# A change to a kernel

A Trainium2 kernel in raw Bass for eight cores. Each change is traced through the code before it is run; then its result is given, and at the end why.

## The inputs

From the reference program:

~~~python
D_MODEL = 1024
BATCH = 8
SEQ = 2048
DEPTH = 1
N_ATTN_HEADS = 8
HEAD_DIM = 64
D_ATTN = N_ATTN_HEADS * HEAD_DIM
D_POOL = D_MODEL - D_ATTN
POOL_WINDOWS = (2, 4, 8, 16)
N_POOL_GROUPS = len(POOL_WINDOWS)
POOL_GROUP_DIM = D_POOL // N_POOL_GROUPS
D_MIX = D_ATTN + D_POOL
D_IN_PROJ = 3 * D_ATTN + D_POOL
MOBA_BLOCK = 256
MOBA_TOPK = 3
Q_CHUNK = 128
ROPE_THETA = 10000.0
D_FF = ((8 * D_MODEL // 3 + 127) // 128) * 128
CONV_WIDTH = 3
RMS_EPS = 1e-6
NEG_INF = -1e30
kernel_name = "hybrid_moba_pool_convffn_layer"
def setup_inputs(seed: int = 0) -> dict:
    key = jax.random.key(seed)
    ks = jax.random.split(key, 16)
    f32 = jnp.float32
    def nrm(k, shape, scale):
        return jax.random.normal(k, shape, f32) * scale
    return {
        "x": nrm(ks[0], (BATCH, SEQ, D_MODEL), 1.0),
        "norm_mix_pre": 1.0 + nrm(ks[1], (DEPTH, D_MODEL), 0.05),
        "w_in": nrm(ks[2], (DEPTH, D_MODEL, D_IN_PROJ), D_MODEL ** -0.5),
        "w_pool": nrm(ks[3], (DEPTH, N_POOL_GROUPS, POOL_GROUP_DIM, POOL_GROUP_DIM), POOL_GROUP_DIM ** -0.5),
        "b_pool": nrm(ks[4], (DEPTH, D_POOL), 0.01),
        "pool_scale": 1.0 + nrm(ks[5], (DEPTH, D_POOL), 0.1),
        "w_out": nrm(ks[6], (DEPTH, D_MIX, D_MODEL), D_MIX ** -0.5),
        "norm_mix_post": 1.0 + nrm(ks[7], (DEPTH, D_MODEL), 0.05),
        "norm_ffn_pre": 1.0 + nrm(ks[8], (DEPTH, D_MODEL), 0.05),
        "w_up": nrm(ks[9], (DEPTH, D_MODEL, 2 * D_FF), D_MODEL ** -0.5),
        "conv_w": nrm(ks[10], (DEPTH, CONV_WIDTH, 1, 2 * D_FF), CONV_WIDTH ** -0.5),
        "conv_b": nrm(ks[11], (DEPTH, 2 * D_FF), 0.01),
        "w_down": nrm(ks[12], (DEPTH, D_FF, D_MODEL), D_FF ** -0.5),
        "norm_ffn_post": 1.0 + nrm(ks[13], (DEPTH, D_MODEL), 0.05),
    }
~~~

## The kernel

This version passes the check below. Parts that the changes do not touch are left out, as marked.

~~~python
import heapq
import numpy as np
from contextlib import ExitStack
import concourse.bass as bass
import concourse.mybir as mybir
from concourse.bass_utils import run_bass_kernel_spmd
from concourse.alu_op_type import AluOpType as ALU
F32 = mybir.dt.float32
BF16 = mybir.dt.bfloat16
AF = mybir.ActivationFunctionType
AX = mybir.AxisListType
S = 2048
D = 1024
NT = 16
NG = 4
H = 8
DH = 64
DFF = 2816
NPAIR = 22
NEG = -30000.0
EPS = 1e-6
SCALE = DH ** -0.5
COMPUTE = ("pe", "act", "dve", "pool")
P_ATT, P_PREP, P_SEC1, P_FFN = 0, 1000000, 2000000, 3000000
class Buf:
    def __init__(self, excl=False):
        self.w = []
        self.r = []
        self.pw = []
        self.excl = excl
    def rd(self):
        return self.w + self.r if self.excl else list(self.w)
    def wr_new(self):
        deps = self.r + self.w
        self.pw = deps
        self.w = []
        self.r = []
        return list(deps)
    def wr_more(self):
        return list(self.pw)
    def all(self):
        return self.r + self.w
class Sched:
    LAT = {("act", "pe"): 0.145, ("dve", "pe"): 0.145, ("pool", "pe"): 0.145, ("pe", "act"): 0.3, ("pe", "dve"): 0.272,
           ("act", "dve"): 0.102, ("act", "pool"): 0.15, ("dve", "act"): 0.093, ("dve", "pool"): 0.143,
           ("pool", "act"): 0.147, ("pool", "dve"): 0.102, ("act", "act"): 0.087, ("dve", "dve"): 0.104,
           ("pool", "pool"): 0.148}
    RATE = 300000.0
    CAST = 230000.0
    def __init__(self, nc, st):
        self.nc = nc
        self.st = st
        self.streams = {e: [] for e in COMPUTE + ("sp",)}
        self.sems = {e: st.enter_context(nc.semaphore("s_" + e)) for e in COMPUTE}
        self.dsem = {}
        self.order = 0
        self.base = 0
    def _collect(self, eng, rd, wr, wp, deps):
        ds = list(deps)
        for b in rd:
            ds += b.rd()
        for b in wr:
            ds += b.wr_new()
        for b in wp:
            ds += b.wr_more()
            if eng == "pe":
                ds += [h for h in b.w if h["eng"] == "pe"]
        return ds
    def _add(self, o, raw, rd, wr, wp, prio=None):
        seen = set()
        o["raw"] = [d for d in raw if id(d) not in seen and not seen.add(id(d))]
        o["idx"] = self.order
        o["prio"] = self.base + self.order if prio is None else prio
        self.order += 1
        self.streams[o["eng"]].append(o)
        for b in rd:
            b.r.append(o)
        for b in list(wr) + list(wp):
            b.w.append(o)
        return o
    @staticmethod
    def cost(eng, n, kind):
        if eng == "pe":
            return max(n, 60) / 2400.0 + 0.0025, n / 2400.0
        if eng == "act":
            occ = 0.051 + n / 1200.0
            if kind == "acc":
# ... lines 88 to 105 left out
        return 0.06, 0.06
    def op(self, eng, fn, rd=(), wr=(), wp=(), deps=(), n=512, kind=None):
        raw = self._collect(eng, rd, wr, wp, deps)
        occ, dur = self.cost(eng, n, kind)
        o = dict(fn=fn, kind="op", sig=False, seq=0, eng=eng, cost=occ, dur=dur)
        return self._add(o, raw, rd, wr, wp)
    def dma(self, queue, key, pairs, rd=(), wr=(), wp=(), deps=(), nbytes=524288, cast=False, prio=None):
        raw = self._collect(queue, rd, wr, wp, deps)
        if key not in self.dsem:
            self.dsem[key] = [self.st.enter_context(self.nc.semaphore("d_" + key)), 0]
        o = dict(kind="dma", key=key, sig=False, seq=0, eng=queue, ndma=len(pairs), nbytes=nbytes, cast=cast,
                 fn=lambda e: [e.dma_start(out=o_, in_=i_) for (o_, i_) in pairs],
                 cost=(0.62 if queue == "pool" else 0.45) * len(pairs))
        return self._add(o, raw, rd, wr, wp, prio)
    def schedule(self):
        ops = [o for s in self.streams.values() for o in s]
# ... lines 122 to 124 left out
        for o in ops:
            for d in o["raw"]:
                users[id(d)].append(o)
            remaining[id(o)] = len(o["raw"])
            ready[id(o)] = 0.0
# ... lines 130 to 138 left out
        for _ in range(len(ops)):
# ... lines 140 to 150 left out
            t, _, e = best
            while wait[e] and wait[e][0][0] <= t + 1e-9:
                c = heapq.heappop(wait[e])
                heapq.heappush(avail[e], c[1:])
# ... lines 155 to 162 left out
            self.est = max(self.est, fin)
            out[e].append(o)
            for u in users[id(o)]:
                if o["kind"] == "dma":
# ... lines 167 to 179 left out
    def emit(self, block):
        self.schedule()
        for e, s in self.streams.items():
            for o in s:
                best = {}
                o["deps"] = []
                for d in o["raw"]:
                    if d["kind"] == "dma":
                        o["deps"].append(d)
                    elif not (d["eng"] == "pe" and e == "pe"):
                        if d["eng"] not in best or best[d["eng"]]["pos"] < d["pos"]:
                            best[d["eng"]] = d
                for d in best.values():
                    d["sig"] = True
                    o["deps"].append(d)
        keyq = {}
        for e, s in self.streams.items():
# ... lines 197 to 228 left out
        block.gpsimd(make("pool"))
        block.scalar(make("act"))
        block.vector(make("dve"))
        block.tensor(make("pe"))
LAST = {}
def build():
    nc = bass.Bass("TRN2", target_bir_lowering=False)
    def din(name, shape):
        return nc.dram_tensor(name, list(shape), F32, kind="ExternalInput").ap()
# ... lines 238 to 254 left out
    out_d = nc.dram_tensor("out", [S, D], F32, kind="ExternalOutput").ap()
    x1_d = nc.dram_tensor("x1s", [S, D], F32, kind="Internal").ap()
    with ExitStack() as st:
        MEM = st.enter_context(nc.sbuf_tensor("MEM", [128, 53184], F32))
        top = [0]
        def carve(n):
            a = top[0]
            top[0] += n
            assert top[0] <= 53184, top[0]
            return a
        def f32v(a, n):
            return MEM[:, a:a + n]
        def b16v(a, n):
            return MEM[:, a:a + n].bitcast(BF16)
        aWIN, aKT, aQT, aVA, aHY = carve(8192), carve(8192), carve(4096), carve(6144), carve(8192)
        aXS, aXN, aRP, aST, aGP, aPL, aPT = carve(4096), carve(1024), carve(4096), carve(1536), carve(1024), carve(2816), carve(2048)
        wqk = [b16v(aWIN + i * 1024, 1024).rearrange("p (c n) -> p c n", c=8) for i in range(4)]
        wvu = [b16v(aWIN + 4096 + i * 2048, 2048).rearrange("p (c n) -> p c n", c=8) for i in range(2)]
# ... lines 273 to 276 left out
        KT = [b16v(aKT + i * 2048, 2048).rearrange("p (h n) -> p h n", h=8) for i in range(4)]
        wst = [f32v(a, 2048).rearrange("p (c n) -> p c n", c=8) for a in (aKT + 2048, aKT + 4096, aKT + 6144, aQT + 2048)]
        QT = [b16v(aQT + i * 2048, 2048).rearrange("p (h n) -> p h n", h=8) for i in range(2)]
        gbuf = [b16v(aQT + i * 512 if i < 4 else (aKT + (i - 4) * 512 if i < 20 else aQT + 2048 + (i - 20) * 512), 512)
                for i in range(NPAIR)]
        VA = b16v(aVA, 6144).rearrange("p (t r n) -> p t r n", t=NT, r=4)
        wd = [b16v(aVA + c * 512 if c < 12 else aWIN + (c - 12) * 512, 512) for c in range(NPAIR)]
        HY = b16v(aHY, 8192).rearrange("p (c n) -> p c n", c=8)
# ... lines 285 to 289 left out
        stg = [[b16v(aST + i * 512 + s * 256, 256) for s in range(2)] for i in range(3)]
        tden = [f32v(aGP + i * 512, 512) for i in range(2)]
        g_fpost = f32v(aGP, 1024)
        poolA = b16v(aPL, 768).rearrange("p (a g n) -> p a g n", a=3, g=4)
        wpool = b16v(aPL + 768, 256).rearrange("p (g n) -> p g n", g=4)
        uring = b16v(aPL + 1024, 1280).rearrange("p (t n) -> p t n", t=5)
        diffs = [b16v(aPL + 2304 + i * 256, 256) for i in range(2)]
        PT = [b16v(aPT + i * 256, 256) for i in range(4)]
# ... lines 298 to 316 left out
        MBT = MEM[0:64, aGM:aGM + 256].bitcast(BF16)
        aT8 = carve(256)
        top8 = f32v(aT8, 256).rearrange("p (a j) -> p a j", j=8)
        MB = b16v(carve(128), 128)
# ... lines 321 to 323 left out
        corr = f32v(aHL + 88, 88).rearrange("p (c k) -> p c k", c=44)
        PS = [st.enter_context(nc.psum_tensor("ps%d" % i, [128, 1024], F32)) for i in range(4)]
        bk = [PS[i // 2][:, (i % 2) * 512:(i % 2) * 512 + 512] for i in range(8)]
        bkh = [b.bitcast(BF16) for b in bk]
        bank = [Buf(excl=True) for _ in range(8)]
        block = st.enter_context(nc.Block())
        sc = Sched(nc, st)
        op, dma = sc.op, sc.dma
        B = {}
        def buf(name):
            if name not in B:
                B[name] = Buf()
            return B[name]
        def W(first, b):
            return dict(wr=[b]) if first else dict(wp=[b])
        sc.base = P_PREP
        dma("act", "c0", [(gcol, gcol_d)], wr=[buf("gcol")], nbytes=4096)
        dma("act", "c1", [(mk, mk_d), (colp, colp_d), (hm, hm_d)], wr=[buf("c1")], nbytes=60000)
        dma("pool", "cst", [(cst, idtri_d)], wr=[buf("cst")], nbytes=131072, cast=True)
        op("pool", lambda e: e.memset(mhalf, -0.5), wr=[buf("mhalf")], n=1, kind="set")
        op("dve", lambda e: e.memset(MEM[64:72, aQT:aQT + 2048], 0.0), wr=[buf("QTm0")], n=1950)
        ones = float(np.array([0x3F803F80], np.uint32).view(np.float32)[0])
        def va_ones(half, deps=()):
            op("dve", lambda e: e.memset(MEM[:, aVA + 3072 * half:aVA + 3072 * half + 3072].rearrange(
                "p (a n) -> p a n", n=96)[:, :, 32:64], ones), wr=[buf("VAones%d" % half)], deps=deps, n=1024)
        va_ones(0)
        op("dve", lambda e: e.memset(kmD, 0.0), wr=[buf("kmD")], n=128)
        def load_x(tt, deps=()):
            s = tt % 4
            dma("sp", "fx%d" % s, [(xs[s], x_d[tt * 128:(tt + 1) * 128, :])], wr=[buf("xs%d" % s)], deps=deps)
        def load_rope(G, deps=()):
            s = G % 2
            dma("sp", "rp%d" % s, [(rpt[s], rope_d[G])], wr=[buf("rp%d" % s)], deps=deps)
        xsrc = {}
        for tt in range(NT):
            xsrc[tt] = (xs[tt % 4], buf("xs%d" % (tt % 4)))
        for i in range(3):
            xsrc[4 + i] = (f32v(aVA + 3072 + 1024 * i, 1024), buf("x%d" % (4 + i)))
        def first_x(tt):
            return dma("sp", "xf%d" % tt, [(xsrc[tt][0], x_d[tt * 128:(tt + 1) * 128, :])], wr=[xsrc[tt][1]])
        WCH = [("qk", i) for i in range(4)] + [("vu", i) for i in range(4)]
        def load_w(n):
            kind, i = WCH[n]
            src = w_qk_d[i] if kind == "qk" else w_vu_d[i]
            dma("sp", "ws%d" % (n % 4), [(wst[n % 4], src)], wr=[buf("ws%d" % (n % 4))], nbytes=1048576)
        def cast_w(n):
            kind, i = WCH[n]
            st_, sb = wst[n % 4], buf("ws%d" % (n % 4))
            for c in range(8):
                dst = wqk[i][:, c, :] if kind == "qk" else wvu[i // 2][:, c, (i % 2) * 256:(i % 2) * 256 + 256]
                db = buf("wqk%d" % i) if kind == "qk" else buf("wvu%d" % (i // 2))
                first = c == 0 and (kind == "qk" or i % 2 == 0)
                if c % 2 == 0:
                    op("dve", lambda e, c=c, dst=dst: e.tensor_scalar(out=dst, in0=st_[:, c, :], scalar1=gcol[:, c:c + 1],
                                                                      scalar2=None, op0=ALU.mult),
                       rd=[sb, buf("gcol")], n=300, kind="x2", **W(first, db))
                else:
                    op("act", lambda e, c=c, dst=dst: e.activation(out=dst, in_=st_[:, c, :], func=AF.Copy,
                                                                   scale=gcol[:, c:c + 1]),
                       rd=[sb, buf("gcol")], n=256, kind="sb", **W(first, db))
        for tt in range(4):
            first_x(tt)
        load_w(0)
        dma("sp", "rp0", [(rpt[0], rope_d[0])], wr=[buf("rp0")])
        for n in range(1, 4):
            load_w(n)
        for tt in range(4, 7):
            first_x(tt)
        dma("sp", "rp1", [(rpt[1], rope_d[1])], wr=[buf("rp1")])
        dma("pool", "c2", [(poolA, poolA_d), (wpool, w_pool_d.rearrange("g i o -> i g o"))], wr=[buf("poolc")],
            nbytes=1048576, cast=True)
        def rsqrt(i, tt):
            v, y, s = rv[i][:, tt:tt + 1], rs[i][:, tt:tt + 1], sq[i][:, tt:tt + 1]
            op("pool", lambda e: e.tensor_scalar(out=v, in0=s, scalar1=1.0 / D, scalar2=EPS, op0=ALU.mult, op1=ALU.add),
               rd=[buf("sq%d_%d" % (i, tt))], wr=[buf("rv%d_%d" % (i, tt))], kind="one")
            op("pool", lambda e: e.tensor_tensor(out=y, in0=v, in1=mhalf, op=ALU.pow),
               rd=[buf("rv%d_%d" % (i, tt)), buf("mhalf")], wr=[buf("rs%d_%d" % (i, tt))], kind="pow")
            return buf("rs%d_%d" % (i, tt))
        hT_b = [buf("hT%d" % t) for t in range(NT)]
        yT_b = [buf("yT%d" % g) for g in range(NG)]
        hT2_b = [buf("hT2_%d" % t) for t in range(NT)]
        VA_b = [buf("VA%d" % t) for t in range(NT)]
        class Ring:
            def __init__(self, ids):
                self.ids = ids
                self.n = 0
            def get(self):
                i = self.ids[self.n % len(self.ids)]
                self.n += 1
                return i
        ring = Ring(list(range(8)))
        nstg = [0]
        def prep_norm(tt, evac):
            xa, xab = xsrc[tt]
            xb = buf("xn%d" % (tt % 2))
            op("act", lambda e: e.activation(out=xn[tt % 2], in_=xa, func=AF.Square, accum_out=sq[0][:, tt:tt + 1]),
               rd=[xab], wr=[xb, buf("sq0_%d" % tt)], n=1024, kind="acc")
            rb = rsqrt(0, tt)
            op("dve", lambda e: e.tensor_scalar(out=xn[tt % 2], in0=xa, scalar1=rs[0][:, tt:tt + 1], scalar2=None, op0=ALU.mult),
               rd=[xab, rb], wr=[xb], n=1024, kind="x2")
            transposes(tt, xb, hT_b[tt], evac, ring.get())
        def transposes(tt, xb, dst_b, evac, b):
            for c in range(8):
                op("pe", lambda e, c=c: e.transpose(out=bkh[b][:, c * 128:(c + 1) * 128],
                                                    in_=xn[tt % 2][:, c * 128:(c + 1) * 128], identity=ident),
                   rd=[xb, buf("cst")], n=128, **W(c == 0, bank[b]))
            op(evac, lambda e: (e.copy if evac == "act" else e.tensor_copy)(
                out=HY[:, :, tt * 128:(tt + 1) * 128], in_=bkh[b].rearrange("p (c n) -> p c n", c=8)),
               rd=[bank[b]], wr=[dst_b], n=1024, kind=None if evac == "act" else "x2")
        def qk_unit(G, kind, hg):
            wi = (0 if kind == "k" else 2) + hg
            bb = [ring.get(), ring.get()]
            for s in range(2):
                for c in range(8):
                    op("pe", lambda e, c=c, s=s: e.matmul(bk[bb[s]], lhsT=wqk[wi][:, c, s * 128:(s + 1) * 128],
                                                          rhs=HY[:, c, G * 512:(G + 1) * 512], start=(c == 0), stop=(c == 7)),
                       rd=[buf("wqk%d" % wi)] + hT_b[4 * G:4 * G + 4], **W(c == 0, bank[bb[s]]))
            rb = buf("rp%d" % (G % 2))
            t_b = [buf("rt%d" % i) for i in range(4)]
            for i, (s, a) in enumerate(((0, 0), (0, 1), (1, 1), (1, 0))):
                op("dve", lambda e, i=i, s=s, a=a: e.tensor_tensor(out=rtmp[i], in0=bk[bb[s]], in1=rpt[G % 2][:, a, :],
                                                                  op=ALU.mult),
                   rd=[bank[bb[s]], rb], wr=[t_b[i]])
            k_ = nstg[0] % 3
            nstg[0] += 1
            sb_ = [buf("stg%d_%d" % (k_, s)) for s in range(2)]
            op("pool", lambda e: e.tensor_tensor(out=stg[k_][0], in0=rtmp[0], in1=rtmp[2], op=ALU.subtract),
               rd=[t_b[0], t_b[2]], wr=[sb_[0]])
            op("pool", lambda e: e.tensor_tensor(out=stg[k_][1], in0=rtmp[3], in1=rtmp[1], op=ALU.add),
               rd=[t_b[1], t_b[3]], wr=[sb_[1]])
            if kind == "k":
                dst, db = KT[G], buf("KT%d_%d" % (G, hg))
                alias = buf("ws%d" % (G - 1)).all() if G else []
            else:
                dst, db = QT[G % 2], buf("QT%d_%d" % (G % 2, hg))
                alias = buf("ws3").all() if G == 1 else []
            for s in range(2):
                dma("pool" if G == 0 else "sp", "sg%d%d_%d" % (G == 0, k_, s), [(dst[32 * s:32 * s + 32, 4 * hg:4 * hg + 4, :], stg[k_][s])],
                    rd=[sb_[s]], deps=alias, nbytes=131072, **W(s == 0, db))
            if kind == "k":
                for s in range(2):
                    op("dve", lambda e, s=s: e.tensor_reduce(out=ksum[:, s, :], in_=stg[k_][s].rearrange("p (j n) -> p j n", j=2),
                                                             axis=AX.X, op=ALU.add),
                       rd=[sb_[s]], wr=[buf("ksum%d" % s)])
                    op("dve", lambda e, s=s: e.tensor_tensor(
                        out=kmD[:, hg, s, :, 2 * G:2 * G + 2], in0=ksum[:, s, :].unsqueeze(1).to_broadcast([128, 4, 2]),
                        in1=hm.unsqueeze(2).to_broadcast([128, 4, 2]), op=ALU.mult),
                       rd=[buf("ksum%d" % s), buf("c1")], wp=[buf("kmD")], n=8)
            return k_
        def gating(G, ks):
            b = ring.get()
            g_v = bk[b][:, 0:256]
            first = [True]
            for i in range(4):
                for hg in range(2):
                    for s in range(2):
                        op("pe", lambda e, i=i, hg=hg, s=s: e.matmul(
                            g_v[:, i * 64 + hg * 32:i * 64 + hg * 32 + 32], lhsT=stg[ks[hg]][s][:, i * 128:(i + 1) * 128],
                            rhs=kmD[:, hg, s, :, :].rearrange("p h j -> p (h j)"), start=(s == 0), stop=(s == 1)),
                           rd=[buf("stg%d_%d" % (ks[hg], s)), buf("kmD")], n=64, **W(first[0], bank[b]))
                        first[0] = False
            def tab(a):
                return mk[:, a, 2 * G:2 * G + 2, :].unsqueeze(2).to_broadcast([128, 2, 16, 8])
            def v4(ap):
                return ap.rearrange("p (q r j) -> p q r j", q=2, r=16)
            gmb, tpb = buf("gm"), buf("top8")
            op("dve", lambda e: e.tensor_tensor(out=v4(gm), in0=v4(g_v), in1=tab(0), op=ALU.add),
               rd=[bank[b], buf("c1")], wr=[gmb], n=256)
            for r in range(32):
                op("dve", lambda e, r=r: e.max(out=top8[:, r, :], in_=gm[:, r * 8:(r + 1) * 8]),
                   rd=[gmb], n=8, **W(r == 0, tpb))
            gm3 = gm.rearrange("p (a j) -> p a j", j=8)
            op("dve", lambda e: e.tensor_tensor(out=gm3, in0=gm3, in1=top8[:, :, 2:3].to_broadcast([128, 32, 8]), op=ALU.is_ge),
               rd=[tpb], wr=[gmb], n=256)
            op("dve", lambda e: e.tensor_tensor(out=v4(gm), in0=v4(gm), in1=tab(1), op=ALU.mult), rd=[buf("c1")], wr=[gmb], n=256)
            for q in range(2):
                op("dve", lambda e, q=q: e.tensor_tensor(
                    out=MB[:, q * 128:(q + 1) * 128].rearrange("p (i j h) -> p i h j", i=2, h=8),
                    in0=gm[:, q * 128:(q + 1) * 128].rearrange("p (i h j) -> p i h j", i=2, h=8),
                    in1=mk[:, 2, 2 * G + q, :].unsqueeze(1).unsqueeze(1).to_broadcast([128, 2, 8, 8]), op=ALU.add),
                   rd=[gmb, buf("c1")], n=128, **W(q == 0, buf("MB")))
            mT = bkh[b][0:64, 512:1024]
            for i in range(4):
                op("pe", lambda e, i=i: e.transpose(out=mT[:, i * 128:(i + 1) * 128], in_=MB[:, i * 64:(i + 1) * 64],
                                                    identity=ident),
                   rd=[buf("MB"), buf("cst")], n=128, **W(i == 0, bank[b]))
            op("dve", lambda e: e.tensor_copy(out=MBT, in_=mT), rd=[bank[b]], wr=[gmb])
            dma("sp", "mbt", [(QT[G % 2][64:72, :, :], MBT)], rd=[gmb],
                wr=[buf("QTm%d" % (G % 2))], nbytes=60000)
        def vu1(tt, s):
            b = ring.get()
            for c in range(8):
                op("pe", lambda e, c=c: e.matmul(bk[b], lhsT=HY[:, c, tt * 128:(tt + 1) * 128], rhs=wvu[s][:, c, :],
                                                 start=(c == 0), stop=(c == 7)),
                   rd=[buf("wvu%d" % s), hT_b[tt]], **W(c == 0, bank[b]))
            if s == 0:
                for r in range(2):
                    op("act", lambda e, r=r: e.copy(
                        out=VA[:, tt, :, 128 * r:128 * r + 64],
                        in_=bk[b].rearrange("p (r two n) -> p r two n", two=2, n=64)[:, :, r, :]),
                       rd=[bank[b]], n=256, **W(r == 0, VA_b[tt]))
            else:
                op("act", lambda e: e.copy(out=uring[:, tt % 5, :], in_=bk[b]), rd=[bank[b]], wr=[buf("ur%d" % (tt % 5))])
        def pool_mix(G):
            yT_b[G].r = sum([hT_b[4 * G + i].all() for i in range(4)], [])
            for g in range(4):
                b = [ring.get(), ring.get()]
                for i in range(4):
                    tt = 4 * G + i
                    op("pe", lambda e, g=g, i=i, tt=tt, b=b: e.matmul(
                        bk[b[0]][:, i * 128:(i + 1) * 128], lhsT=uring[:, tt % 5, g * 128:(g + 1) * 128],
                        rhs=poolA[:, 2 if tt == 0 else 0, g, :], start=True, stop=(tt == 0)),
                       rd=[buf("ur%d" % (tt % 5)), buf("poolc")], n=128, **W(i == 0, bank[b[0]]))
                    if tt > 0:
                        op("pe", lambda e, g=g, i=i, tt=tt, b=b: e.matmul(
                            bk[b[0]][:, i * 128:(i + 1) * 128], lhsT=uring[:, (tt - 1) % 5, g * 128:(g + 1) * 128],
                            rhs=poolA[:, 1, g, :], start=False, stop=True),
                           rd=[buf("ur%d" % ((tt - 1) % 5)), buf("poolc")], wp=[bank[b[0]]], n=128)
                df = diffs[g % 2]
                op("act", lambda e, df=df, b=b: e.copy(out=df, in_=bk[b[0]]), rd=[bank[b[0]]], wr=[buf("df%d" % (g % 2))])
                op("pe", lambda e, g=g, df=df, b=b: e.matmul(bk[b[1]], lhsT=wpool[:, g, :], rhs=df, start=True, stop=True),
                   rd=[buf("df%d" % (g % 2)), buf("poolc")], wr=[bank[b[1]]])
                op("dve", lambda e, g=g, b=b: e.tensor_scalar(
                    out=HY[:, 4 + g, G * 512:(G + 1) * 512], in0=bk[b[1]], scalar1=colp[:, g:g + 1],
                    scalar2=colp[:, 4 + g:5 + g], op0=ALU.add, op1=ALU.mult),
                   rd=[bank[b[1]], buf("c1")], **W(g == 0, yT_b[G]))
        def attn(G):
            nkt = 4 * G + 4
            its = [(h, kt) for h in range(H) for kt in range(nkt)]
            N = len(its)
            def qk(n):
                h, kt = its[n]
                nd = kt - 4 * G
                c0 = max(0, nd) * 128
                b = n % 2
                op("pe", lambda e: e.matmul(bk[b][:, c0:512], lhsT=KT[kt // 4][0:72, h, (kt % 4) * 128:(kt % 4) * 128 + 128],
                                            rhs=QT[G % 2][0:72, h, c0:512], start=True, stop=(nd < 0)),
                   rd=[buf("KT%d_%d" % (kt // 4, h // 4)), buf("QT%d_%d" % (G % 2, h // 4)), buf("QTm%d" % (G % 2)),
                       buf("KTind%d" % (kt // 4))], wr=[bank[b]], n=512 - c0)
                if nd >= 0:
                    op("pe", lambda e: e.matmul(bk[b][:, c0:c0 + 128], lhsT=ident, rhs=tri, start=False, stop=True),
                       rd=[buf("cst")], wp=[bank[b]], n=128)
            qk(0)
            qk(1)
            for n in range(N):
                h, kt = its[n]
                c0 = max(0, kt - 4 * G) * 128
                b, p = n % 2, n % 4
                pb = 2 + h % 2
                op("act", lambda e, c0=c0, b=b, p=p: e.activation(out=PT[p][:, c0:512], in_=bk[b][:, c0:512], func=AF.Exp,
                                                                  scale=SCALE),
                   rd=[bank[b]], wr=[buf("PT%d" % p)], n=512 - c0)
                op("pe", lambda e, h=h, kt=kt, c0=c0, p=p, pb=pb: e.matmul(
                    bk[pb][:, c0:512], lhsT=VA[:, kt, h // 2, 64 * (h % 2):64 * (h % 2) + 128], rhs=PT[p][:, c0:512],
                    start=(kt == 0), stop=(kt == nkt - 1)),
                   rd=[buf("PT%d" % p), VA_b[kt], buf("VAones%d" % (kt // 8))], n=512 - c0, **W(kt == 0, bank[pb]))
                if n + 2 < N:
                    qk(n + 2)
                if kt == nkt - 1:
                    r = h % 2
                    v0, d0 = 64 * r, 64 * (1 - r)
                    tb, rcb, rib = buf("tden%d" % r), buf("rec%d" % r), buf("rinv%d" % r)
                    op("dve", lambda e, pb=pb, r=r, d0=d0: e.transpose(out=tden[r][d0:d0 + 64, :], in_=bk[pb][d0:d0 + 64, :]),
                       rd=[bank[pb]], wr=[tb])
                    op("dve", lambda e, r=r, v0=v0, d0=d0: e.reciprocal(
                        out=rec[v0:v0 + 64, r, :], in_=tden[r][d0:d0 + 64, :].rearrange("p (b k) -> p b k", k=32)[:, :, 0]),
                       rd=[tb], wr=[rcb], n=16, kind="x8")
                    op("dve", lambda e, r=r, v0=v0: e.transpose(
                        out=rinv[r][v0:v0 + 64, :], in_=rec[v0:v0 + 64, r, :].unsqueeze(2).to_broadcast([64, 16, 32])),
                       rd=[rcb], wr=[rib])
                    op("dve", lambda e, h=h, pb=pb, r=r, v0=v0: e.tensor_tensor(
                        out=HY[v0:v0 + 64, h // 2, G * 512:(G + 1) * 512], in0=bk[pb][v0:v0 + 64, :],
                        in1=rinv[r][v0:v0 + 64, :], op=ALU.mult),
                       rd=[bank[pb], rib], wp=[yT_b[G]])
        x1w = [None] * NT
        bulk = []
        def pair_rd(p):
            return [bank[2 * p], bank[2 * p + 1]]
        def sec1(tt):
            G, s, p = tt // 4, tt % 4, 2 + tt % 2
            load_x(tt)
            for dh in range(2):
                for c in range(8):
                    op("pe", lambda e, c=c, dh=dh: e.matmul(
                        PS[p][:, dh * 512:(dh + 1) * 512], lhsT=HY[:, c, tt * 128:(tt + 1) * 128],
                        rhs=w_out_sb[:, c, dh * 512:(dh + 1) * 512], start=(c == 0), stop=(c == 7)),
                       rd=[yT_b[G], buf("w_out%d" % dh)], **W(c == 0, bank[2 * p + dh]))
            xb, nb, xsb = buf("xn%d" % (tt % 2)), buf("n1a%d" % (tt % 2)), buf("xs%d" % s)
            op("act", lambda e: e.activation(out=xn[tt % 2], in_=PS[p][:, :], func=AF.Square, accum_out=sq[1][:, tt:tt + 1]),
               rd=pair_rd(p), wr=[xb, buf("sq1_%d" % tt)], n=1024, kind="acc")
            rb = rsqrt(1, tt)
# ... lines 615 to 619 left out
            x1w[tt] = dma("sp", "x1w%d" % s, [(x1_d[tt * 128:(tt + 1) * 128, :], xs[s])], rd=[xsb])
            op("act", lambda e: e.activation(out=xn[tt % 2], in_=xs[s], func=AF.Square, accum_out=sq[2][:, tt:tt + 1]),
               rd=[xsb], wr=[xb, buf("sq2_%d" % tt)], n=1024, kind="acc")
            rb2 = rsqrt(2, tt)
# ... lines 624 to 631 left out
        def load_wu(n):
            s = n % 4
            dma("pool", "wu%d" % s, [(wu[s], w_up_d[n % NPAIR])], wr=[buf("wu%d" % s)], deps=wu_alias[s] if n < 4 else (),
                nbytes=1048576, cast=True)
        def up_section(g, pairs, alias_tA, alias_g):
            prev = [None]
            halo_al = union(["c1"])
            for p in range(NPAIR):
                n = g * NPAIR + p
                ws = n % 4
                for half in range(2):
# ... lines 643 to 646 left out
                    for c in range(8):
                        for tb in range(2):
                            op("pe", lambda e, c=c, half=half, pr=pr, ws=ws, tb=tb: e.matmul(
# ... lines 650 to 652 left out
                               rd=[buf("wu%d" % ws)] + hT2_b[8 * g + 4 * tb:8 * g + 4 * tb + 4],
                               **W(c == 0, bank[2 * pr + tb]))
                    pb = pair_rd(pr)
                    op("act", lambda e, pr=pr, ch=ch, ts=ts: e.activation(
                        out=tA[ts], in_=PS[pr][:, :], func=AF.Identity, scale=cwb[:, ch, 2:3], bias=cwb[:, ch, 3:4]),
                       rd=pb + [buf("cwb")], wr=[tA_b[ts]], deps=alias_tA if u < 4 else (), n=1024, kind="ptr")
# ... lines 659 to 673 left out
                if g == 0:
                    load_wd(p, buf("wu%d" % ws).pw[-1:])
                def fin(n=n, p=p):
                    tg, tv = (2 * n) % 4, (2 * n + 1) % 4
                    op("act", lambda e: e.activation(out=tA[tg], in_=tA[tg], func=AF.Silu), rd=[tA_b[tg]], wr=[tA_b[tg]],
                       n=1024, kind="sb")
                    op("pool", lambda e: e.tensor_tensor(out=gbuf[p], in0=tA[tg], in1=tA[tv], op=ALU.mult),
                       rd=[tA_b[tg], tA_b[tv]], wr=[g_b[p]], deps=alias_g(p) if g == 0 else (), n=1024)
                if prev[0] is not None:
                    prev[0]()
                prev[0] = fin
            prev[0]()
        outs = []
        def down(g):
            for i in range(8):
                tt = 8 * g + i
                p, s = i % 4, tt % 4
                xsb = buf("xs%d" % s)
                dma("sp", "x%d" % s, [(xs[s], x1_d[tt * 128:(tt + 1) * 128, :])], wr=[xsb], deps=[x1w[tt]])
                order = [(dh, c) for c in range(NPAIR) for dh in range(2)] if i == 0 else \
                    [(dh, c) for dh in range(2) for c in range(NPAIR)]
                for dh, c in order:
                    op("pe", lambda e, c=c, dh=dh, i=i, p=p: e.matmul(
                        bk[2 * p + dh], lhsT=gbuf[c][:, i * 128:(i + 1) * 128], rhs=wd[c][:, dh * 512:(dh + 1) * 512],
                        start=(c == 0), stop=(c == NPAIR - 1)),
                       rd=[g_b[c], buf("wd%d" % c)], **W(c == 0, bank[2 * p + dh]))
                nb = buf("n1b%d" % (tt % 2))
                op("act", lambda e, p=p, tt=tt: e.activation(out=n1b[tt % 2], in_=PS[p][:, :], func=AF.Square,
                                                             accum_out=sq[0][:, tt:tt + 1]),
                   rd=pair_rd(p), wr=[nb, buf("sq0_%d" % tt)], deps=n1_alias, n=1024, kind="acc")
                rb = rsqrt(0, tt)
                op("dve", lambda e, p=p, tt=tt: e.scalar_tensor_tensor(
                    out=n1b[tt % 2], in0=PS[p][:, :], scalar=rs[0][:, tt:tt + 1], in1=g_fpost, op0=ALU.mult, op1=ALU.mult),
                   rd=pair_rd(p) + [rb, buf("g3")], wr=[nb], n=1024)
                op("dve", lambda e, tt=tt, s=s: e.tensor_tensor(out=xs[s], in0=n1b[tt % 2], in1=xs[s], op=ALU.add),
                   rd=[nb], wr=[xsb], n=1024)
                outs.append(dma("sp", "o%d" % s, [(out_d[tt * 128:(tt + 1) * 128, :], xs[s])], rd=[xsb]))
        def union(names):
            return sum([buf(n).all() for n in names], [])
        def prep(G):
            sc.base = P_PREP
            for tt in range(4 * G, 4 * G + 4):
                prep_norm(tt, "act" if tt < 8 and tt % 2 else "dve")
            if G == 0:
                first_x(7)
                for n in range(4):
                    cast_w(n)
                    load_w(n + 4)
                bulk.append(buf("ws3").w[-1])
            for g in ([0] if G == 0 else [1, 2, 3] if G == 1 else []):
                dma("pool", "blk%d" % g, [(KT[g][64:72, :, :], blk_d[:, g * 512:(g + 1) * 512].unsqueeze(1).to_broadcast([8, H, 512]))],
                    wr=[buf("KTind%d" % g)], deps=buf("ws%d" % (g - 1)).all() if g else [], nbytes=65536, cast=True)
            if G == 1:
                op("dve", lambda e: e.memset(MEM[64:72, aQT + 2048:aQT + 4096], 0.0), wr=[buf("QTm1")], deps=buf("ws3").all(), n=1950)
            if G == 1:
                xal = sum([xsrc[i][1].all() for i in (4, 5, 6)], [])
                for t in range(8, NT):
                    VA_b[t].r = list(xal)
                va_ones(1, xal)
            ks = []
            for kind, hg in (("k", 0), ("k", 1), ("q", 0), ("q", 1)):
                k_ = qk_unit(G, kind, hg)
                if kind == "q":
                    ks.append(k_)
            if G >= 2:
                gating(G, ks)
            for s in range(2):
                if G == 0:
                    cast_w(4 + 2 * s)
                    cast_w(5 + 2 * s)
                if G == 1 and s == 1:
                    pool_mix(0)
                for tt in range(4 * G, 4 * G + 4):
                    vu1(tt, s)
            if 1 <= G < 3:
                for tt in range(4 * G + 4, 4 * G + 8):
                    load_x(tt, bulk)
                load_rope(G + 1, bulk)
            if G > 0:
                pool_mix(G)
        prep(0)
        ring = Ring([4, 5, 6, 7])
        sc.base = P_ATT
        attn(0)
        prep(1)
        sc.base = P_ATT
        attn(1)
        prep(2)
        prep(3)
        sc.base = P_SEC1
        w_al = union(["wvu0", "wvu1"])
        w_out_v = w_out_d.rearrange("(c p) n -> p c n", p=128)
        for i in range(2):
            dma("pool", "wout%d" % i, [(w_out_sb[:, :, i * 512:(i + 1) * 512], w_out_v[:, :, i * 512:(i + 1) * 512])],
                wr=[buf("w_out%d" % i)], deps=union(["wqk%d" % i for i in range(4)]), nbytes=2097152, cast=True)
        dma("sp", "g12", [(g_post, gains_d[0]), (g_fpre, gains_d[1])], wr=[buf("g12")], deps=w_al, nbytes=1048576)
        dma("sp", "cwb", [(cwb, cwb_d)], wr=[buf("cwb")], deps=union(["top8"]), nbytes=90000)
        for i in range(2):
            buf("n1a%d" % i).r = list(w_al)
        sc.base = P_ATT
        attn(2)
        sc.base = P_SEC1
        for tt in range(8):
            sec1(tt)
        sc.base = P_ATT
        attn(3)
        dma("sp", "g3", [(g_fpost, gains_d[2])], wr=[buf("g3")], deps=union(["tden0", "tden1"]))
        wu_alias[0] = union(["poolc"])
        wu_alias[1] = union(["ur%d" % i for i in range(5)])
        pt_al = union(["PT%d" % i for i in range(4)] + ["rinv0", "rinv1"])
        wu_alias[2] = wu_alias[3] = pt_al
        sc.base = P_SEC1
        for tt in range(8, 16):
            sec1(tt)
        sc.base = P_FFN
        for n in range(4):
            load_wu(n)
        va_al = union(["VA%d" % t for t in range(NT)] + ["VAones0", "VAones1"])
        wo_al = union(["w_out0", "w_out1", "g12"])
        w_down_v = w_down_d.rearrange("(c p) n -> p c n", p=128)
        rp_al = union(["rp0", "rp1"] + ["rt%d" % i for i in range(4)])
        q_al = [union(["QT%d_0" % s, "QT%d_1" % s, "QTm%d" % s]) for s in range(2)]
        k_al = union(["KT%d_%d" % (g, h) for g in range(NG) for h in range(2)] + ["KTind%d" % g for g in range(NG)])
        def alias_g(p):
            return q_al[0] if p < 4 else (k_al if p < 20 else q_al[1])
        def pairs(u):
            return u % 2 if u < 10 else (u - 10) % 4
        def load_wd(c, dep=()):
            dma("pool", "wd%d" % c, [(wd[c], w_down_v[:, c, :])], wr=[buf("wd%d" % c)],
                deps=(va_al if c < 12 else wo_al) + list(dep), cast=True)
        n1_alias = ()
        for i in range(2):
            buf("n1b%d" % i).r = buf("n1a%d" % i).all()
        up_section(0, pairs, rp_al, alias_g)
        hb, cb_ = buf("halo"), buf("corr")
        op("pool", lambda e: e.tensor_tensor(out=corr[:, :, 0], in0=halo[:, :, 1], in1=cwb[:, :, 1], op=ALU.mult),
           rd=[hb, buf("cwb")], wr=[cb_], n=44)
        op("pool", lambda e: e.tensor_tensor(out=corr[:, :, 1], in0=halo[:, :, 1], in1=cwb[:, :, 0], op=ALU.mult),
           rd=[hb, buf("cwb")], wp=[cb_], n=44)
        op("pool", lambda e: e.tensor_tensor(out=halo[:, :, 0], in0=halo[:, :, 0], in1=cwb[:, :, 0], op=ALU.mult),
           rd=[buf("cwb")], wr=[hb], n=44)
# ... lines 815 to 819 left out
        op("sp", lambda e: e.nop(), deps=outs)
        sc.emit(block)
        LAST["sched"] = sc
    return nc
def host_prep(inputs):
# ... lines 825 to 827 left out
    w_qk = np.empty((4, 128, 8, 256), f)
    for i, (off, hg) in enumerate(((512, 0), (512, 1), (0, 0), (0, 1))):
        for s in range(2):
            for h in range(4):
                a = off + (4 * hg + h) * 64 + 32 * s
                w_qk[i, :, :, s * 128 + h:s * 128 + 128:4] = wi4[:, :, a:a + 32].transpose(1, 0, 2)
    w_vu = np.stack([wi4[:, :, 1024 + 256 * i:1280 + 256 * i].transpose(1, 0, 2) for i in range(4)])
# ... lines 835 to 881 left out
_NC_CACHE = {}
def kernel(**inputs):
    shared = host_prep(inputs)
    x = np.asarray(inputs["x"], np.float32)
    if "nc" not in _NC_CACHE:
        _NC_CACHE["nc"] = build()
    nc = _NC_CACHE["nc"]
    in_maps = [dict(shared, x=np.ascontiguousarray(x[b])) for b in range(8)]
    res = run_bass_kernel_spmd(nc, in_maps, core_ids=list(range(8)))
    return np.stack([r["out"] for r in res.results], axis=0).astype(np.float32)
~~~

## The check

Each version is built for the chip and then run in the instruction-level simulator with its race detector on. The run must end, and the outputs must be finite and agree with the reference within bounds. A version can fail by a data race, a semaphore race, a deadlock, NaN or inf, wrong values, a read of memory that it has not written, or a refusal by the build. The simulator fills memory that was never written with NaN and refuses most reads of bytes that still belong to an earlier tile.

## Change 1, to the kernel above

~~~diff
--- before.py
+++ after.py
@@ -359,9 +359,10 @@
             xsrc[tt] = (xs[tt % 4], buf("xs%d" % (tt % 4)))
         for i in range(3):
             xsrc[4 + i] = (f32v(aVA + 3072 + 1024 * i, 1024), buf("x%d" % (4 + i)))
+        xsrc[7] = (f32v(aGP, 1024), buf("x7"))
         def first_x(tt):
             return dma("sp", "xf%d" % tt, [(xsrc[tt][0], x_d[tt * 128:(tt + 1) * 128, :])], wr=[xsrc[tt][1]])
-        WCH = [("qk", i) for i in range(4)] + [("vu", i) for i in range(4)]
+        WCH = [("qk", i) for i in (0, 2, 1, 3)] + [("vu", i) for i in range(4)]
         def load_w(n):
             kind, i = WCH[n]
             src = w_qk_d[i] if kind == "qk" else w_vu_d[i]
@@ -387,7 +388,7 @@
         dma("sp", "rp0", [(rpt[0], rope_d[0])], wr=[buf("rp0")])
         for n in range(1, 4):
             load_w(n)
-        for tt in range(4, 7):
+        for tt in range(4, 8):
             first_x(tt)
         dma("sp", "rp1", [(rpt[1], rope_d[1])], wr=[buf("rp1")])
         dma("pool", "c2", [(poolA, poolA_d), (wpool, w_pool_d.rearrange("g i o -> i g o"))], wr=[buf("poolc")],
@@ -525,7 +526,6 @@
             else:
                 op("act", lambda e: e.copy(out=uring[:, tt % 5, :], in_=bk[b]), rd=[bank[b]], wr=[buf("ur%d" % (tt % 5))])
         def pool_mix(G):
-            yT_b[G].r = sum([hT_b[4 * G + i].all() for i in range(4)], [])
             for g in range(4):
                 b = [ring.get(), ring.get()]
                 for i in range(4):
@@ -546,7 +546,7 @@
                 op("dve", lambda e, g=g, b=b: e.tensor_scalar(
                     out=HY[:, 4 + g, G * 512:(G + 1) * 512], in0=bk[b[1]], scalar1=colp[:, g:g + 1],
                     scalar2=colp[:, 4 + g:5 + g], op0=ALU.add, op1=ALU.mult),
-                   rd=[bank[b[1]], buf("c1")], **W(g == 0, yT_b[G]))
+                   rd=[bank[b[1]], buf("c1")], wp=[yT_b[G]])
         def attn(G):
             nkt = 4 * G + 4
             its = [(h, kt) for h in range(H) for kt in range(nkt)]
@@ -710,52 +710,67 @@
                 outs.append(dma("sp", "o%d" % s, [(out_d[tt * 128:(tt + 1) * 128, :], xs[s])], rd=[xsb]))
         def union(names):
             return sum([buf(n).all() for n in names], [])
-        def prep(G):
+        def norms(G):
             sc.base = P_PREP
             for tt in range(4 * G, 4 * G + 4):
-                prep_norm(tt, "act" if tt < 8 and tt % 2 else "dve")
-            if G == 0:
-                first_x(7)
-                for n in range(4):
-                    cast_w(n)
-                    load_w(n + 4)
-                bulk.append(buf("ws3").w[-1])
+                prep_norm(tt, "act" if tt < 4 and tt % 2 else "dve")
+        def qk_all(G):
             for g in ([0] if G == 0 else [1, 2, 3] if G == 1 else []):
                 dma("pool", "blk%d" % g, [(KT[g][64:72, :, :], blk_d[:, g * 512:(g + 1) * 512].unsqueeze(1).to_broadcast([8, H, 512]))],
                     wr=[buf("KTind%d" % g)], deps=buf("ws%d" % (g - 1)).all() if g else [], nbytes=65536, cast=True)
             if G == 1:
                 op("dve", lambda e: e.memset(MEM[64:72, aQT + 2048:aQT + 4096], 0.0), wr=[buf("QTm1")], deps=buf("ws3").all(), n=1950)
-            if G == 1:
-                xal = sum([xsrc[i][1].all() for i in (4, 5, 6)], [])
-                for t in range(8, NT):
-                    VA_b[t].r = list(xal)
-                va_ones(1, xal)
             ks = []
-            for kind, hg in (("k", 0), ("k", 1), ("q", 0), ("q", 1)):
+            for kind, hg in (("k", 0), ("q", 0), ("k", 1), ("q", 1)):
                 k_ = qk_unit(G, kind, hg)
                 if kind == "q":
                     ks.append(k_)
-            if G >= 2:
-                gating(G, ks)
-            for s in range(2):
-                if G == 0:
-                    cast_w(4 + 2 * s)
-                    cast_w(5 + 2 * s)
-                if G == 1 and s == 1:
-                    pool_mix(0)
-                for tt in range(4 * G, 4 * G + 4):
-                    vu1(tt, s)
-            if 1 <= G < 3:
-                for tt in range(4 * G + 4, 4 * G + 8):
-                    load_x(tt, bulk)
-                load_rope(G + 1, bulk)
-            if G > 0:
-                pool_mix(G)
-        prep(0)
+            return ks
+        def next_x(G):
+            for tt in range(4 * G, 4 * G + 4):
+                load_x(tt, bulk)
+            load_rope(G, bulk)
+        def vu(G, s):
+            for tt in range(4 * G, 4 * G + 4):
+                vu1(tt, s)
+            if s == 1:
+                yT_b[G].pw = sum([hT_b[4 * G + i].all() for i in range(4)], [])
+        def prep(G):
+            norms(G)
+            ks = qk_all(G)
+            gating(G, ks)
+            vu(G, 0)
+            vu(G, 1)
+            if G < 3:
+                next_x(G + 1)
+            pool_mix(G)
+        norms(0)
+        for n in range(4):
+            cast_w(n)
+            load_w(n + 4)
+        bulk.append(buf("ws3").w[-1])
+        qk_all(0)
+        norms(1)
+        for n in range(4, 8):
+            cast_w(n)
+        xal = sum([xsrc[i][1].all() for i in (4, 5, 6)], [])
+        for t in range(8, NT):
+            VA_b[t].r = list(xal)
+        for i in range(2):
+            buf("tden%d" % i).r = xsrc[7][1].all()
+        va_ones(1, xal)
         ring = Ring([4, 5, 6, 7])
+        qk_all(1)
+        vu(0, 0)
+        vu(0, 1)
         sc.base = P_ATT
         attn(0)
-        prep(1)
+        sc.base = P_PREP
+        vu(1, 0)
+        pool_mix(0)
+        vu(1, 1)
+        next_x(2)
+        pool_mix(1)
         sc.base = P_ATT
         attn(1)
         prep(2)
~~~

### Trace

1. Diff, in order.
   - `xsrc[7] = (f32v(aGP, 1024), buf("x7"))`: row tile 7 moves from `xs[3]` to the bytes of `tden[0]`, `tden[1]` and later `g_fpost`.
   - `WCH` order for qk becomes 0, 2, 1, 3, which changes which `wst` slot stages which `wqk`.
   - `first_x` loop now covers 4..7; the later `first_x(7)` is gone.
   - `pool_mix`: the `yT_b[G].r = ...` line goes, and the write becomes `wp=[yT_b[G]]`.
   - `prep` splits into `norms`, `qk_all`, `next_x`, `vu`, with `yT_b[G].pw = ...` at the end of `vu(G, 1)`. Unit order becomes k0, q0, k1, q1, which touches `stg` slots.
   - The top-level sequence: norms 0, casts 0..3, qk 0, norms 1, casts 4..7, alias settings, ring shrink, qk 1, vu 0, attn 0, vu(1,0), pool_mix 0, vu(1,1), next_x 2, pool_mix 1, attn 1.

2. x7 size and bytes. `carve(1024)` gives aGP 1024 words; `f32v(aGP, 1024)` fills exactly that, and `tden[i]` is aGP + 512i, 512 words. `first_x(7)` writes under `x7`, and `prep_norm(7)` reads `xab = buf("x7")` on ACT and DVE. Does the first `tden` write wait? After `norms(1)`, `buf("tden%d" % i).r = xsrc[7][1].all()` gives both bufs the load and both readers. `attn(0)` writes with `wr=[tb]`, so `wr_new` returns them. `g_fpost` waits on tden through `union(["tden0", "tden1"])`. Closed. Key `xf7` existed already, so no semaphore is added.

3. xs[3] without tile 7. Its first load is tile 3; the next is `load_x(11)` in `next_x(2)`, with `wr=[buf("xs3")]`, which waits for the load and readers of tile 3. Tiles 11 and 15 still take `xsrc` = xs[3]. Closed.

4. Weight staging. `load_w(n)` and `cast_w(n)` both decode `WCH[n]`. n = 0 is wqk0 in wst[0], n = 1 is wqk2 in wst[1], n = 2 is wqk1, n = 3 is wqk3. `qk_unit` uses `wi = (0 or 2) + hg` and reads `buf("wqk%d" % wi)`, so content and name agree. n = 4..7 are vu 0..3; the first part of each `wvu` (i even) is cast before the second, so the `wr` precedes the `wp`. `load_w(4)` follows `cast_w(0)` with `wr` on ws0. `bulk` takes `ws3.w[-1]` after `load_w(7)`. Closed.

5. KT/QT over wst. KT[1] is wst[0], KT[2] is wst[1], KT[3] is wst[2], QT[1] is wst[3]. The aliases are snapshots of `buf("ws..").all()`, so they must be taken after casts 4..7. `qk_all(0)` comes before those casts: it touches KT[0] at aKT and QT[0] at aQT only, and blk0 with no deps. `qk_all(1)`, with blk1..3 and the QTm1 memset, comes after `cast_w(7)`. The snapshots then hold the second loads and all their readers. Closed.

6. VA over x4..x6. x4 is at aVA + 3072, tile 8's start (384 words per tile). `xal` is taken after `norms(1)`, so it includes both readers of each tile. VA_b[8..15].r gets it and `va_ones(1, xal)` too. `vu(0)` and `vu(1)` write tiles 0..7 only, below 3072. Closed.

7. stg slots, `nstg % 3`. G0: k0 = 0, q0 = 1, k1 = 2, q1 = 0. G1: 1, 2, 0, 1. G2 (from 8): k0 = 2, q0 = 0, k1 = 1, q1 = 2, so ks = [0, 2]. Does k1 overwrite q0 before `gating(2)`? It has slot 1, so no. G3 (from 12): 0, 1, 2, 0, ks = [1, 0]. Distinct. Each stg rewrite has `wr=[sb_]`, waiting on the DMA of the earlier trip, so two DMAs on one `sg` key are not in flight together. The key includes `G == 0`, so a key keeps one queue.

8. kmD. Writes use `wp`, and pw is empty, so does G3's write overrun `gating(2)`'s read? G3's k unit needs hT 12..15, whose four transposes take all of banks 4..7. Ring use after the shrink is 8 + 4 + 4 + 4 + 8 + 4 + 8 = 40 gets before `norms(2)`, again a multiple of 4; any four successive gets cover the gating bank, whose earlier users are chained by `bank` wr. The transpose therefore follows the gating matmuls, and G3's kmD write follows it. Closed.

9. HY: hT against yT. Attention writes chunks 0..3 of columns G*512.., pool_mix chunks 4..7, over hT of the same columns. `vu(G, 1)` sets `yT_b[G].pw` to all readers and writers of the four hT bufs. Readers are qk_unit, vu s = 0 and vu s = 1. G0: qk_all(0), vu(0,0), vu(0,1) all precede the snapshot, and attn(0) follows. G1: qk_all(1), vu(1,0), vu(1,1) precede it; pool_mix(1) and attn(1) follow. G2, G3: the order inside `prep` is the same. `wr_more` returns pw for every `wp`. No `wr` on yT remains, so `w` keeps every attention and pool write, and sec1's `rd` of `yT_b[G]` collects all of them. pool_mix no longer waits for attention, but their chunks are disjoint. Closed. How hT2 takes over HY lies partly in left-out lines; yT's `r` and `w` still hold sec1's reads and the writes.

10. uring, tt % 5. vu(0,1) fills 0..3. pool_mix(0) reads 0..3 before vu(1,1) writes 4, 0, 1, 2; those writes have `wr` on `ur`. pool_mix(1) reads tiles 3..7 in slots 3, 4, 0, 1, 2. vu(2,1) writes 3, 4, 0, 1 after that, and pool_mix(2) still finds tile 7 in slot 2. Closed.

11. PSUM and rope. `norms(1)` uses the eight-bank ring before `ring = Ring([4, 5, 6, 7])`; attn(0) takes banks 0..3 with `wr=[bank[b]]`, waiting on the evacuations. The Trainium skill asks for PSUM to be guarded by bank across engines; `bank` is exclusive and covers every reader. rp0 is reloaded by `next_x(2)` after qk_all(0)'s reads, rp1 by `next_x(3)` in prep(2) after qk_all(1)'s.

12. Scheduling. `schedule` is partly left out. Every dependency points to an earlier-created op, so no cycle arises. `sc.base = P_PREP` is restored after attn(0), and `norms` restores it for prep(2). The evacuation of tiles 5 and 7 moves to DVE `tensor_copy`, as even tiles do.

13. Weighing: every moved read has its bytes written under its own name. The riskiest new access is attention's write of HY over hT with only `wp`; `yT_b[G].pw = sum(...)`, placed after both vu loops and before attention, closes it. The tden assignment closes the next. The forecast is a pass.

Verdict before the run: it passes the check (chance of passing: 88 in 100).

### Result

The version passed the check. It also gave the right result on a Trainium2 chip.

## Why change 1 passed

A near version failed with a data race:

~~~text
RaceCondition: Single-core race (core 0)
READ(MEM) without proper synchronization with prior op WRITE(MEM) which is DVE instruction #72, but this READ is only synchronized with DVE instructions through #70.
Prior Instruction I-2887 : DVE StreamTranspose out=[dt.float32@MEM_set+3449344:[[53184, 64], [1, 512]]] in=[dt.float32@ps1_set+65536:[[1024, 64], [1, 512]]]  update:S[s_dve]++1
Current Instruction I-1225 : ACT Activation out=[dt.bfloat16@MEM_set+78848:[[106368, 128], [1, 1024]], dt.float32@MEM_set+51591:[[53184, 128], [1, 1]]] in=[dt.float32@MEM_set+45568:[[53184, 128], [1, 1024]], 0, 1, 0] func=ActivationFunctionType.Square  update:S[s_act]++1
~~~

From that version to this one (the hunks that bear on the fault; 3 others are left out):

~~~diff
--- before.py
+++ after.py
@@ -712,13 +711,9 @@
         def union(names):
             return sum([buf(n).all() for n in names], [])
-        def prep(G):
+        def norms(G):
             sc.base = P_PREP
             for tt in range(4 * G, 4 * G + 4):
-                prep_norm(tt, "act" if tt < 8 and tt % 2 else "dve")
-            if G == 0:
-                for n in range(4):
-                    cast_w(n)
-                    load_w(n + 4)
-                bulk.append(buf("ws3").w[-1])
+                prep_norm(tt, "act" if tt < 4 and tt % 2 else "dve")
+        def qk_all(G):
             for g in ([0] if G == 0 else [1, 2, 3] if G == 1 else []):
                 dma("pool", "blk%d" % g, [(KT[g][64:72, :, :], blk_d[:, g * 512:(g + 1) * 512].unsqueeze(1).to_broadcast([8, H, 512]))],
@@ -726,37 +721,55 @@
             if G == 1:
                 op("dve", lambda e: e.memset(MEM[64:72, aQT + 2048:aQT + 4096], 0.0), wr=[buf("QTm1")], deps=buf("ws3").all(), n=1950)
-            if G == 1:
-                xal = sum([xsrc[i][1].all() for i in (4, 5, 6)], [])
-                for t in range(8, NT):
-                    VA_b[t].r = list(xal)
-                for i in range(2):
-                    buf("tden%d" % i).r = xsrc[7][1].all()
-                va_ones(1, xal)
             ks = []
-            for kind, hg in (("k", 0), ("k", 1), ("q", 0), ("q", 1)):
+            for kind, hg in (("k", 0), ("q", 0), ("k", 1), ("q", 1)):
                 k_ = qk_unit(G, kind, hg)
                 if kind == "q":
                     ks.append(k_)
-            if G >= 2:
-                gating(G, ks)
-            for s in range(2):
-                if G == 0:
-                    cast_w(4 + 2 * s)
-                    cast_w(5 + 2 * s)
-                if G == 1 and s == 1:
-                    pool_mix(0)
-                for tt in range(4 * G, 4 * G + 4):
-                    vu1(tt, s)
-            if 1 <= G < 3:
-                for tt in range(4 * G + 4, 4 * G + 8):
-                    load_x(tt, bulk)
-                load_rope(G + 1, bulk)
-            if G > 0:
-                pool_mix(G)
-        prep(0)
+            return ks
+        def next_x(G):
+            for tt in range(4 * G, 4 * G + 4):
+                load_x(tt, bulk)
+            load_rope(G, bulk)
+        def vu(G, s):
+            for tt in range(4 * G, 4 * G + 4):
+                vu1(tt, s)
+            if s == 1:
+                yT_b[G].pw = sum([hT_b[4 * G + i].all() for i in range(4)], [])
+        def prep(G):
+            norms(G)
+            ks = qk_all(G)
+            gating(G, ks)
+            vu(G, 0)
+            vu(G, 1)
+            if G < 3:
+                next_x(G + 1)
+            pool_mix(G)
+        norms(0)
+        for n in range(4):
+            cast_w(n)
+            load_w(n + 4)
+        bulk.append(buf("ws3").w[-1])
+        qk_all(0)
+        norms(1)
+        for n in range(4, 8):
+            cast_w(n)
+        xal = sum([xsrc[i][1].all() for i in (4, 5, 6)], [])
+        for t in range(8, NT):
+            VA_b[t].r = list(xal)
+        for i in range(2):
+            buf("tden%d" % i).r = xsrc[7][1].all()
+        va_ones(1, xal)
         ring = Ring([4, 5, 6, 7])
+        qk_all(1)
+        vu(0, 0)
+        vu(0, 1)
         sc.base = P_ATT
         attn(0)
-        prep(1)
+        sc.base = P_PREP
+        vu(1, 0)
+        pool_mix(0)
+        vu(1, 1)
+        next_x(2)
+        pool_mix(1)
         sc.base = P_ATT
         attn(1)
~~~

The easiest place to break is the storage of row tile 7: `xsrc[7] = (f32v(aGP, 1024), buf("x7"))` occupies the same words as `tden[0]` and `tden[1]`, under another buffer name. Dependencies are collected by name when an op is created, so tile 7's readers must exist, and be put in `tden`'s `r`, before `attn(0)` creates its transposes.

Here `norms(1)` creates the Square and the scaling that read x7. Then `buf("tden%d" % i).r = xsrc[7][1].all()` runs, and only then `attn(0)`, whose `wr=[tb]` collects those readers.

The near version called `attn(0)` before `prep(1)`, and `prep(1)` held both tile 7's norm and the assignment. The first `tden` writes therefore had no link to x7. Its message names the pair: the read starts at word 45568, which is aGP. The DVE StreamTranspose starts at 3449344 = 64 × 53184 + 45568, which is `tden[0]` with `d0` = 64. The Square's output at 78848 is `xn[1]`, as an odd tile requires. The transpose overwrote words that the Square had yet to read.

The rule is the code's own: `wr_new` returns only what is already in `r` and `w`. In the first kernel tile 7 sat in `xs[3]`, so no `tden` overlap arose.

The trace in hindsight. The forecast was right. Step 2 decided it: it places `buf("tden%d" % i).r = xsrc[7][1].all()` after `norms(1)` and before `attn(0)`, which is the order the near version lacked. Step 13 ranks this line second, behind the `HY` writes; the near run, which had the `tden` line but only after `attn(0)`, shows that its place is needed, while dropping the `pw` line is not run.

The recount agrees: 40 ring gets in step 8, the `stg` slots in step 7 and the `uring` slots in step 10. Step 12 rests partly on the left-out `schedule`, and step 9 leaves the hT2 takeover to left-out lines; the pass settles both for the simulator, and the chip result was right too.

To carry over. When a buffer is placed over another's bytes and the order is kept by copying one name's readers into the other's list, check that the copy runs after those readers are created and before the first op that writes under the second name.
